# A change to a kernel

A Trainium2 kernel in raw Bass. Each change is traced through the code before it is run; then its result is given, and at the end why.

## The inputs

From the reference program:

~~~python
D_MODEL = 1024
BATCH = 1
SEQ = 512
DEPTH = 1
HEAD_DIM = 64
N_HEADS = D_MODEL // HEAD_DIM
NSA_HEADS = N_HEADS // 2
SWA_HEADS = N_HEADS - NSA_HEADS
NSA_KV = 2
NSA_GROUP = NSA_HEADS // NSA_KV
SWA_KV = 2
SWA_GROUP = SWA_HEADS // SWA_KV
MIX_WIDTH = (NSA_HEADS + SWA_HEADS) * HEAD_DIM
SWA_WINDOW = 128
NSA_WINDOW = 512
CMP_LEN = 32
CMP_STRIDE = 16
CMP_HIDDEN = 256
SLC_BLOCK = 64
SLC_TOPK = 16
NSA_BRANCHES = 3
BAND_QBLOCK = 128
SLC_QCHUNK = 64
D_FF = 2816
CONV_WIDTH = 3
ROPE_THETA = 10000.0
RMS_EPS = 1e-6
NEG = -1e30
BIG = 1e9
IN_SIZES = [
    NSA_HEADS * HEAD_DIM,
    NSA_KV * HEAD_DIM, NSA_KV * HEAD_DIM,
    NSA_KV * HEAD_DIM, NSA_KV * HEAD_DIM,
    NSA_KV * HEAD_DIM, NSA_KV * HEAD_DIM,
    NSA_HEADS * NSA_BRANCHES,
    SWA_HEADS * HEAD_DIM,
    SWA_KV * HEAD_DIM, SWA_KV * HEAD_DIM,
]
IN_WIDTH = int(sum(IN_SIZES))
IN_SPLITS = [int(v) for v in np.cumsum(IN_SIZES)[:-1]]
DEPTH_2 = 2
BLOCK_Q = 128
EPS = 1e-6
NEG_INF = -1e30
def setup_inputs(seed=0):
    out = dict(first_inputs(seed))
    for name, value in second_inputs(seed + 1).items():
        if name != "x":
            out[name + "_2"] = value
    return out
def setup_inputs(seed=0):
    import zlib
    import numpy as np
    out = dict(_drawn_inputs(seed))
    spreads = {}
    factors = {'swa_sinks': 6.745,
     'conv_b': 2.997,
     'l0_mla_q_a_norm_2': 8.0,
     'l0_mla_kv_a_norm_2': 2.849,
     'l0_mla_q_norm_2': 8.0,
     'l0_mla_k_norm_2': 8.0,
     'l1_fox_q_norm_2': 4.805,
     'l1_fox_k_norm_2': 5.897}
    for name, (base, spread) in spreads.items():
        noise = np.random.default_rng([zlib.crc32(name.encode()), seed]).standard_normal(out[name].shape)
        drawn = base * np.exp(spread * noise) if base else spread * noise
        out[name] = __import__('jax').numpy.asarray(drawn.astype(out[name].dtype))
    for name, factor in factors.items():
        out[name] = (out[name] * factor).astype(out[name].dtype)
    return out
~~~

## The kernel

This version passes the check below. Parts that the changes do not touch are left out, as marked.

~~~python
from contextlib import ExitStack
import concourse.bass as bass
from concourse import mybir
P = 128
SEQ = 512
D = 1024
NT = SEQ // P
KD = D // P
DFF = 2816
KF = DFF // P
HD = 64
EPS = 1e-6
NEG = -1e30
W = 512
SLAB = 1024
# ... lines 16 to 28 left out
AX = mybir.AxisListType
# ... lines 30 to 36 left out
        self.sem, self.n, self.base, self.before, self.newest = sem, 0, 0, 0, None
# ... lines 38 to 41 left out
    def done(self, sem, value):
        self.newest = (sem, value)
        return sem, 1
# ... lines 45 to 47 left out
        self.before, self.n = self.n, 0
# ... lines 49 to 52 left out
def build(nc, A, out):
    top = ExitStack()
    sems = {}
    def sem(name):
        name = shared.get(name, (name, 0))[0]
        if name not in sems:
            sems[name] = top.enter_context(nc.semaphore(name))
        return sems[name]
# ... lines 61 to 86 left out
    def at(name, value):
        name, start = shared.get(name, (name, 0))
        return sem(name), value + start
    def sb(name, shape, dt=F32, ctx=top):
        return ctx.enter_context(nc.sbuf_tensor(name, shape, dt))
    ps = top.enter_context(nc.psum_tensor("ps", [P, 8 * W], F32))
    def bank(b, n=W, at=0, rows=P):
        return ps[0:rows, b * W + at:b * W + at + n]
# ... lines 95 to 97 left out
    w_lo = sb("w_lo", [P, 4, SLAB], F32R)
# ... lines 99 to 101 left out
    ident = sb("ident", [P, P])
    ident_b = sb("ident_b", [P, P], BF16)
    causal = sb("causal", [P, P], BF16)
    strict = sb("strict", [P, P], BF16)
    band = sb("band", [P, P], BF16)
    ident_x = sb("ident_x", [P, P], BF16)
    causal_x = sb("causal_x", [P, P], BF16)
# ... lines 109 to 117 left out
    g_col = sb("g_col", [P, 4])
    rot = sb("rot", [P, 4 * ROPE])
    m_table = sb("m_table", [P, 2, 2, NT, ROPE])
    f_bias = sb("f_bias", [P, 16])
    k_rope = sb("k_rope", [P, NT, ROPE])
    ss = sb("ss", [P, 32])
    var = sb("var", [P, 32])
# ... lines 125 to 131 stand in the diff
    lay = ExitStack()
    xt_hi = sb("xt_hi", [P, KD, SEQ], F32R, lay)
    xt_lo = sb("xt_lo", [P, KD, SEQ], F32R, lay)
    lay.close()
    lay = ExitStack()
    q_st = sb("q_st", [P, 2, SEQ], F32, lay)
    prob = sb("prob", [P, 4, SEQ], F32, lay)
    prob_t = sb("prob_t", [P, 2, SEQ], F32, lay)
    sb_ln = sb("sb_ln", [P, 4, SEQ], F32, lay)
    lay.close()
    lay = ExitStack()
    sb("before_cat", [P, 8 * SEQ], F32, lay)
    cat_e = sb("cat_e", [P, NT, 8 * CMP], F32, lay)
    cat_t = sb("cat_t", [P, NT, 8 * CMP], F32, lay)
    lay.close()
    lay = ExitStack()
    x_hold = sb("x_hold", [P, 2 * KD, SEQ], F32, lay)
    u = ExitStack()
    hid_hi = sb("hid_hi", [P, KF, SEQ], F32R, u)
    hid_lo = sb("hid_lo", [P, KF, SEQ], F32R, u)
    u.close()
    u = ExitStack()
    qt1 = sb("qt1", [HD, 16, SEQ], F32, u)
    kt1 = sb("kt1", [HD, 8, SEQ], F32, u)
    vct = sb("vct", [HD, 2, SEQ], F32, u)
    v1 = sb("v1", [P, NT, 6 * HD], F32, u)
    o_ = ExitStack()
# ... lines 159 to 172 left out
    u.close()
    u = ExitStack()
    qm = sb("qm", [MQK, 8, SEQ], F32, u)
    qs = sb("qs", [HD, 8, SEQ], F32, u)
    ksb = sb("ksb", [HD, 8, SEQ], F32, u)
    v2 = sb("v2", [P, NT, D], F32, u)
    ckv_hi = sb("ckv_hi", [P, SEQ], F32R, u)
    ckv_lo = sb("ckv_lo", [P, SEQ], F32R, u)
    kk = ExitStack()
    km = sb("km", [MQK, 8, SEQ], F32, kk)
    kk.close()
    cq_hi = sb("cq_hi", [P, 2, SEQ], F32R, kk)
    cq_lo = sb("cq_lo", [P, 2, SEQ], F32R, kk)
    kk.close()
    u.close()
    u = ExitStack()
# ... lines 189 to 204 stand in the diff
    c_raw = sb("c_raw", [2 * KF, 4, P], F32, u)
    pe_raw = sb("pe_raw", [CMPS, 2, P], F32, u)
    pos_i = sb("pos_i", [P, NT], I32, u)
    pos_f = sb("pos_f", [P, NT], F32, u)
    inv_f = sb("inv_f", [P, ROPE // 2], F32, u)
    ang = sb("ang", [P, NT, ROPE // 2], F32, u)
    turn = sb("turn", [P, NT, ROPE // 2], F32, u)
# ... lines 212 to 215 left out
    u.close()
    u_hold = sb("u_hold", [P, 2 * KF * SEQ], F32, lay)
# ... lines 218 to 259 left out
    def sp_group(e, grp, slabs, stride=W):
# ... lines 261 to 264 left out
    def gain_load(e, n, wait=None):
# ... lines 266 to 290 left out
    def sp_ffn(e, up, down, wg, wu, off_u, wd, mid):
# ... lines 292 to 294 left out
        with e.Fori(0, 2) as c:
            slabs = down_slabs(wd, c * W)
# ... lines 297 to 299 left out
    def _(e):
        ph = phases
# ... lines 302 to 320 left out
        slabs = (two_kt(iw, 0, 416) + two_kt(iw, 416, W) + [[(0, cols(qw, 0, 384, slice(0, 2)))]] + two_kt(iw, 928, W)
# ... lines 322 to 342 left out
    def split_slab(e, grp, s, width):
        n = 4 * grp + s
        e.wait_ge(raw_full[s % 2], 64 * grp + 32 * (s // 2 + 1))
        free = n - 3
        wait_apart(e, slab_used, free)
        r = raw[:, s % 2, 0:width]
        e.tensor_scalar(w_hi[:, s, 0:width], r, 1.0, 0.0, ALU.mult, ALU.add).then_inc(split, 1)
        e.wait_ge(split, 2 * n + 1)
        e.tensor_tensor(w_lo[:, s, 0:width], r, w_hi[:, s, 0:width].bitcast(F32), ALU.subtract).then_inc(split, 1)
    def split_cols(e, grp, s, k, n):
# ... lines 353 to 358 left out
        e.tensor_scalar(view(w_hi[:, s, :]), view(raw[:, s % 2, :]), 1.0, 0.0, ALU.mult, ALU.add).then_inc(split, 1)
        e.wait_ge(split, 2 * m + 1)
        e.tensor_tensor(view(w_lo[:, s, :]), view(raw[:, s % 2, :]), view(w_hi[:, s, :].bitcast(F32)),
                        ALU.subtract).then_inc(split, 1)
    def split_all(e, phase, first=0, widths=(SLAB,) * 4):
        with e.Fori(first, phase.groups) as gi:
            for s in range(4):
                split_slab(e, gi + phase.g0, s, widths[s])
    def split_down(e, phase):
        with e.Fori(0, 2) as c:
            for q in range(3):
                for s in range(4):
                    split_slab(e, 3 * c + (phase.g0 + q), s, W if q == 2 and s >= 2 else SLAB)
    def prob_at(g, x):
        n = (4 - g % 4) * P
        if x == 0:
            a = (0, 512, 896, 1152)[g % 4]
            return tok[:, a:a + n]
        if g % 2 == 0:
            a = (1280, None, 1792)[g % 4]
# ... lines 379 to 393 stand in the diff
        def one_head(hd, hh):
            e.tensor_copy(q_st[0:rows, hh, :], q_src(hd)).then_inc(sem(f"{ph}_q"), 1)
        for hh in range(2):
            if before:
                e.wait_ge(*at(f"{before[0]}_qk", before[1] - 4 + 4 * hh))
            one_head(hh, hh)
        with e.Fori(1, iters) as j:
            for hh in range(2):
                e.wait_ge(*at(f"{ph}_qk", 8 * j + (4 * hh - 4)))
# ... lines 403 to 408 left out
    def _(e):
        consts = sem("consts")
        e.memset(ident[:, :], 0.0).then_inc(consts, 1)
        e.memset(one[:, :], 1.0).then_inc(consts, 1)
        for m in (causal, strict, band):
# ... lines 414 to 429 left out
        e.tensor_copy(ident_b[:, :], ident[:, :]).then_inc(consts, 1)
        ph = phases
# ... lines 432 to 435 left out
        stage_queries(e, "nsa", lambda hd: heads(qt1, hd if isinstance(hd, int) else hd % 8), HD, 8,
                      [at("in1_tpa", 13), at("in1_tpd", 13), (slab_used, 4 * (ph["cmp"].g0 + 2)), at("cat_s", 1)])
        stage_queries(e, "swa", lambda hd: heads(qt1, hd + 8), HD, 4, [], ("nsa", 64))
        split_all(e, ph["out1"])
        split_all(e, ph["up1"])
        split_down(e, ph["down1"])
        for n, slab0, slabs, k in IN2:
            for i in range(slab0, slab0 + slabs):
                split_cols(e, ph["in2"].g0 + i // 4, i % 4, k, n)
        stage_queries(e, "att2", lambda hd: heads(qm, hd), MQK, 4,
                      [at("in2_tpa", 12), at("in2_tpd", 15), (slab_used, 4 * ph["in2"].g0 + 19)])
        stage_queries(e, "stk", lambda hd: heads(qs, hd), HD, 4, [], ("att2", 32))
        split_all(e, ph["out2"])
        split_all(e, ph["up2"])
        split_down(e, ph["down2"])
        for s in range(4):
            split_cols(e, ph["in3"].g0, s, 2, W)
        e.memset(tri[:, :], 1.0).then_inc(consts, 1)
        e.memset(ones[:, :], 1.0).then_inc(consts, 1)
        e.memset(dk[:, :, :], 0.0).then_inc(consts, 1)
        e.wait_ge(consts, 20)
        sel(tri[:, :], ALU.is_ge, 0.0, 0, [[1, P]], -1)
        for s in range(4):
            split_cols(e, ph["in3"].g0 + 1, s, 2, 16)
        split_all(e, ph["in3"], 2)
        picks = sem("picks")
        for i, a in enumerate((8, 16, 64, 72, 80)):
# ... lines 463 to 469 stand in the diff
    def staged(name, c):
        return tok_b if name == "in2" and c == K0 else tok3
    def alternate(items, scale=None):
        return [(off, w, (dst, scale), "ad"[i % 2]) for i, (off, w, dst) in enumerate(items)]
    T_IN1 = [
        alternate([(64 * i, HD, qt1[:, i, :]) for i in range(8)]),
        alternate([(0, HD, kt1[:, 0, :]), (64, HD, kt1[:, 1, :]), (128, HD, vct[:, 0, :]), (192, HD, vct[:, 1, :]),
# ... lines 477 to 494 left out
    T_IN3 = [alternate([(P * i, P, (qf, kf)[c // 2][:, 4 * (c % 2) + i, :]) for i in range(4)],
# ... lines 496 to 525 left out
    def pe_project(e, name, chunks, plan, turns, tok_waits, xt, turn, hooks=None):
        g0 = phases[name].g0
        hooks = hooks or {}
        def tile(c, s, t):
            n, s0, slabs, ks, x_of = chunks[c]
# ... lines 531 to 548 left out
        def input_there(t):
            e.wait_ge(*at(f"{xt}_lo", 2 * t + 2))
# ... lines 551 to 609 left out
    def pe_to_xt(e, name, src, ready, t):
        e.wait_ge(*ready(t))
        for q in range(2):
            i = 2 * t + q
            if i >= 4 and name in ("n1", "x2"):
                e.wait_ge(*at(f"{name}_lo", i - 3))
# ... lines 616 to 645 left out
    def pe_slabs(e, name, c, s0, kts, x_of, hid=None):
        phase = phases[name]
        per = phase.groups // 2
        last = DOWN_KTS[-1][-1] if hid else KD - 1
        for s, kt in enumerate(kts, s0):
            e.wait_ge(split, 2 * (4 * (per * c + phase.g0) + s) + 2)
            if hid and c == 0:
                e.wait_ge(*at(f"{hid}_lo", 2 * (kt[-1] // 2) + 2))
# ... lines 654 to 692 left out
    def pe_up(e, name, xt, turn):
        g0 = phases[name].g0
# ... lines 695 to 711 left out
        for T, tiles in ((slice(0, SEQ // 2), 2), (slice(SEQ // 2, SEQ), 4)):
            e.wait_ge(*at(f"{xt}_lo", 2 * tiles))
# ... lines 714 to 728 left out
        return lambda kt: (ap3[:, kt, hd * HD:(hd + 1) * HD] if isinstance(hd, int)
                           else ap3[:, kt, bass.ds(hd * HD, HD)])
    def span(cfg, i):
        return (max(0, i - 1) if cfg["band"] else 0), i + 1
    def ahead(stage, j, k, last):
        if k < 8:
            stage(j, k)
        elif not last:
            stage(j + 1, k - 8)
    def turner(g, y):
        return "a" if y == 1 and g % 2 == 0 else "d"
    def is_turned(name, g, y):
        k = turner(g, y)
        n = sum(turner(gg, yy) == k for gg in range(g + 1) for yy in range(2) if (gg, yy) <= (g, y))
        return at(f"{name}_pt{k}", n)
    def turned_probs(cfg, g, y):
        i = 3 - g % 4
# ... lines 746 to 784 stand in the diff
                for s, v in cfg["banks"]:
# ... lines 786 to 806 stand in the diff
        def scores(j, k):
            hh, i = k // 4, 3 - k % 4
            k0, k1 = span(cfg, i)
            n = (k1 - k0) * P
            if k % 4 == 0:
                e.wait_ge(*at(f"{name}_q", 2 * j + (hh + 1)))
            o = bank(k % 4, n)
            e.matmul(o, q_st[0:cfg["dh"], hh, i * P:(i + 1) * P], cfg["k"](2 * j + hh)[:, k0 * P:k1 * P],
                     start=True, stop=False)
            last = k1 - k0 - 1
            if cfg["band"] and i > 0:
                e.matmul(bank(k % 4, P), ident_b[:, :], band[:, :], start=False, stop=False)
            e.matmul(bank(k % 4, P, last * P), ident_b[:, :], cfg["mask"][:, :], start=False, stop=True).then_inc(
                sem(f"{name}_qk"), 1)
        def turn_probs(j, k):
            k0, k1 = span(cfg, 3 - k % 4)
            e.wait_ge(*at(f"{name}_p", 8 * j + (k + 1)))
            for x in range(k1 - k0):
                m = e.transpose(bank(4 + k % 2, P, x * P), prob[:, k % 4, x * P:(x + 1) * P], ident[:, :])
            m.then_inc(sem(f"{name}_tp"), 1)
        def values(j, k):
            k0, k1 = span(cfg, 3 - k % 4)
            v = cfg["v"](2 * j + k // 4)
            e.wait_ge(*at(f"{name}_pt", 8 * j + (k + 1)))
            e.wait_ge(*at(f"{name}_ofree", 8 * j + (k + 1)))
            for x in range(k1 - k0):
                m = e.matmul(bank(6 + k % 2, HD), prob_t[:, k % 2, x * P:(x + 1) * P], v(k0 + x),
                             start=x == 0, stop=x == k1 - k0 - 1)
            m.then_inc(sem(f"{name}_pv"), 1)
# ... lines 836 to 895 left out
        g0 = phases["cmp"].g0
# ... lines 897 to 1019 left out
    def act_rstd(e, od, name, k, n, a=0, step=1):
# ... lines 1021 to 1079 left out
    def act_turned(e, od, name, plan, c):
        for i, (cc, (off, w, dst, kind), _, count) in enumerate(plan):
# ... lines 1082 to 1084 left out
            if kind == "s":
                e.activation(dst[0], bank(ODD[i % 4]), ACT.Copy).then_inc(*od.done(*at(f"{name}_tph", i + 1)))
            else:
                dst, scale = dst
                src = bank(ODD[i % 4], W, 0, w)
                if scale is None:
                    e.activation(dst, src, ACT.Copy).then_inc(*od.done(*at(f"{name}_tpa", count)))
                else:
                    e.activation(dst, src, ACT.Copy, scale=scale).then_inc(*od.done(*at(f"{name}_tpa", count)))
# ... lines 1094 to 1113 left out
    def act_up(e, od, name, conv_layer):
        g0 = phases[name].g0
        def chunk(gi, even):
            first = isinstance(gi, int) and gi == 0
            for j in range(4):
# ... lines 1119 to 1122 left out
                if conv_layer:
# ... lines 1124 to 1126 left out
                    scale, bias = tap(2), tap(3)
                    if not first:
                        wait_apart(e, *at(f"{name}_lo", 2 * gi + (j % 2 - 1)))
                    e.activation(half_u[:, 2 * (j % 2) + j // 2, :], bank((ODD, EVEN)[even][j]), ACT.Identity,
                                 scale=scale, bias=bias).then_inc(*od.done(*at(f"{name}_s", 4 * gi + (j + 1))))
# ... lines 1132 to 1139 left out
            for k in range(2):
                src = half_u[:, 2 * k + (0 if conv_layer else 1), :]
                high = hid_tile(hid_hi, 2 * gi + k)
                wait_apart(e, *at(f"{name}_h", 2 * gi + (k + 1)))
                e.activation(high, src, ACT.Copy).then_inc(*od.done(*at(f"{name}_hi", 2 * gi + (k + 1))))
# ... lines 1145 to 1162 left out
    def act_attend(e, od, cfg):
        name = cfg["name"]
        def probs(j, k):
            k0, k1 = span(cfg, 3 - k % 4)
            n = (k1 - k0) * P
            c, slot = k % 8, k % 4
            if cfg["band"]:
                its_sink = column(sink, 2 * j + k // 4)
                wait_apart(e, *at(f"{name}_nm", 8 * j + (k + 1)))
                e.activation(esink[:, c:c + 1], its_sink, ACT.Exp, bias=nmax[:, c:c + 1]).then_inc(*od.own())
            else:
                e.wait_ge(*at(f"{name}_nm", 8 * j + (k + 1)))
            e.activation(prob[:, slot, 0:n], bank(slot, n), ACT.Exp, bias=nmax[:, c:c + 1],
                         accum_out=den[:, c:c + 1]).then_inc(*od.done(*at(f"{name}_p", 8 * j + (k + 1))))
        def body(j, last):
            for k in range(1, 9):
                ahead(turned, j, k, last)
                ahead(probs, j, k + 3, last)
        def turned(j, k):
            k0, k1 = span(cfg, 3 - k % 4)
            n = (k1 - k0) * P
            e.wait_ge(*at(f"{name}_tp", 8 * j + (k + 1)))
            e.wait_ge(*at(f"{name}_pv", 8 * j + (k + 1)))
            e.activation(prob_t[:, k % 2, 0:n], bank(4 + k % 2, n), ACT.Copy).then_inc(
                *od.done(*at(f"{name}_pt", 8 * j + (k + 1))))
        steps(e, od, cfg, lambda: (probs(0, 0), probs(0, 1), probs(0, 2), turned(0, 0), probs(0, 3)), body,
              8 if cfg["band"] else 0)
    def act_pair_attend(e, od, cfg):
# ... lines 1191 to 1218 stand in the diff
            n = (4 - k % 4) * P
            e.wait_ge(*at(f"{name}_qk", 8 * j + (k + 1)))
            a = sb_ln[:, k % 4, 0:n]
            e.activation(a, bank(k % 4, n), ACT.Abs).then_inc(*od.own())
            e.wait_ge(*od.latest())
            e.activation(a, a, ACT.Exp, scale=-1.0).then_inc(*od.own())
            e.wait_ge(*od.latest())
            e.activation(a, a, ACT.Ln, bias=1.0).then_inc(*od.done(*at(f"{name}_ln", 8 * j + (k + 1))))
        def probs(j, k):
            n = (4 - k % 4) * P
            e.wait_ge(*at(f"{name}_w", 8 * j + (k + 1)))
            a = prob[:, k % 4, 0:n]
            e.activation(a, a, ACT.Exp).then_inc(*od.done(*at(f"{name}_p", 8 * j + (k + 1))))
        def fin(j, k):
            o = cfg["v"](2 * j + k // 4)(3 - k % 4)
            wait_apart(e, *at(f"{name}_pv", 8 * j + (k + 3)))
            e.activation(o, bank(6 + k % 2, HD), ACT.Copy).then_inc(*od.done(*at(f"{name}_ofree", 8 * j + (k + 3))))
# ... lines 1236 to 1250 left out
    def _(e):
        od = Order(sem("act_own"))
# ... lines 1253 to 1267 left out
        g0 = phases["in1"].g0
        def copy1(c):
            cp = sem("in1_copy")
            def put(t):
                last = 4 * c + t + 1
                if c in (0, 3):
                    e.activation(tok3[:, t, 0:W], bank(EVEN[t]), ACT.Copy, scale=0.125).then_inc(*od.done(cp, last))
                elif c == 1:
                    e.activation(tok3[:, t, 0:384], bank(EVEN[t], 384), ACT.Copy).then_inc(*od.own())
                    e.activation(v1[:, t, 0:P], bank(EVEN[t], P, 384), ACT.Copy).then_inc(*od.done(cp, last))
                else:
                    e.activation(tok3[:, t, 0:P], bank(EVEN[t], P), ACT.Copy).then_inc(*od.own())
                    if c == 2:
                        e.activation(gate[:, t, :], bank(EVEN[t], 24, 256), ACT.Exp, scale=-1.0).then_inc(*od.own())
                    v_at = P if c == 2 else 2 * P
                    e.activation(v1[:, t, v_at:v_at + P], bank(EVEN[t], P, P), ACT.Copy).then_inc(*od.done(cp, last))
            return put
        for c in range(5):
            act_copies(e, od, "in1", c, 4 * (g0 + c + 1), copy1(c), plan, True)
            act_turned(e, od, "in1", plan, c)
            if c == 2:
                for kv in range(2):
                    e.wait_ge(*at("cmp_raw", kv + 1))
                    e.activation(f_hi[:, kv, :, :], f_raw[:, kv, :, :], ACT.Copy).then_inc(
# ... lines 1292 to 1297 left out
        for i in range(2):
            e.wait_ge(*at("cat_e", i + 1))
            a = cat_e[:, 2 * i:2 * i + 2, :]
            e.activation(a, a, ACT.Exp).then_inc(*od.done(*at("cat_x", i + 1)))
        for i in range(2):
            e.wait_ge(*at("cat_tp", i + 1))
            e.activation(cat_t[:, 2 * i:2 * i + 2, :].rearrange("p a b -> p (a b)"), bank(6 + i), ACT.Copy).then_inc(
# ... lines 1305 to 1313 left out
        def copy2(c):
            cp = sem("in2_copy")
            def put(t):
                last = 4 * c + t + 1
                if c == 0:
                    e.activation(tok3[:, t, 0:384], bank(EVEN[t], 384), ACT.Copy).then_inc(*od.own())
                    e.activation(k_rope[:, t, :], bank(EVEN[t], ROPE, 384), ACT.Copy).then_inc(*od.own())
                    if t:
                        e.wait_ge(*od.latest())
                    e.activation(dump[:, 0:QR], bank(EVEN[t], QR), ACT.Square, accum_out=ss[:, t:t + 1]).then_inc(
                        *od.own())
                    e.activation(dump[:, QR:QR + KVR], bank(EVEN[t], KVR, QR), ACT.Square,
                                 accum_out=ss[:, 4 + t:5 + t]).then_inc(*od.done(cp, last))
                elif c in (SQ, SK):
                    e.activation(tok3[:, t, 0:W], bank(EVEN[t]), ACT.Copy, scale=0.125 if c == SQ else 1.0).then_inc(
                        *od.done(cp, last))
                elif c == SV:
                    e.activation(v2[:, t, W:D], bank(EVEN[t]), ACT.Copy).then_inc(*od.done(cp, last))
                elif c in (Q0, Q1):
                    e.activation(tok3[:, t, 0:384], bank(EVEN[t], 384), ACT.Copy).then_inc(*od.done(cp, last))
                    act_head_squares(e, od, "in2", HEAD_CHUNKS[c], t, tok3[:, t, 0:384])
                else:
                    rows = staged("in2", c)[:, t, 0:384].rearrange("p (h d) -> p h d", d=MQK)
                    kv = bank(EVEN[t]).rearrange("p (h d) -> p h d", d=P)
                    e.activation(rows[:, :, 0:HD], kv[:, :, 0:HD], ACT.Copy).then_inc(*od.own())
                    e.activation(rows[:, :, HD:MQK], k_rope[:, t, :].unsqueeze(1).broadcast_to([P, 4, ROPE]),
                                 ACT.Copy).then_inc(*od.own())
                    a = (c == K1) * 4 * HD
                    e.activation(v2[:, t, a:a + 4 * HD].rearrange("p (h d) -> p h d", d=HD), kv[:, :, HD:P],
                                 ACT.Copy).then_inc(*od.done(cp, last))
# ... lines 1344 to 1361 left out
        def copy3(c):
            cp = sem("in3_copy")
            def put(t):
                last = 4 * wide("in3", c) + t + 1
                if c < 5:
                    rows = tok3[:, t, :].rearrange("p (h d) -> p h d", d=HD)
                    e.activation(rows, bank(EVEN[t]).rearrange("p (h d) -> p h d", d=HD), ACT.Copy).then_inc(
                        *od.done(cp, last))
                    act_head_squares(e, od, "in3", FOX_CHUNKS[c], t, rows)
                else:
                    e.activation(v3[:, t, (c - 5) * W:(c - 4) * W], bank(EVEN[t]), ACT.Copy).then_inc(*od.done(cp, last))
# ... lines 1373 to 1392 left out
    def dve_refine(e, od, name, k, n, a=0, step=1):
# ... lines 1394 to 1401 left out
    def dve_rstd(e, od, name, k, n, count, a=0, step=1):
# ... lines 1403 to 1438 left out
    def dve_out(e, od, name, post_gain, norm, gain):
# ... lines 1440 to 1445 left out
        for p in range(2):
# ... lines 1447 to 1452 left out
            for t in pair:
                if name in POSTS:
                    a = 8 + 2 * t
                    for c in range(2):
                        e.scalar_tensor_tensor(out=y[:, c, :], in0=out_half(name, c, t), scalar=rstd[:, a:a + 1],
                                               in1=gains[:, post_gain % 2, c * W:(c + 1) * W], op0=ALU.mult,
                                               op1=ALU.mult).then_inc(*od.own())
                    e.wait_ge(*od.latest())
                    e.tensor_tensor(h[:, t, :], h[:, t, :], y.rearrange("p a b -> p (a b)"), ALU.add).then_inc(
                        *od.done(*at(f"{name}_res", t + 1)))
                    e.wait_ge(*od.latest())
                else:
                    out_done(e, name, 1, t)
                    e.tensor_tensor(h[:, t, W:D], out_half(name, 1, t), h[:, t, W:D], ALU.add).then_inc(
# ... lines 1467 to 1474 left out
    def dve_turned(e, od, name, plan, c):
        for i, (cc, (off, w, dst, kind), _, count) in enumerate(plan):
            if cc != c or kind == "a":
                continue
            if kind == "s":
                e.wait_ge(*at(f"{name}_tph", i + 1))
                e.tensor_tensor(dst[1], bank(ODD[i % 4]), dst[0].bitcast(F32), ALU.subtract).then_inc(
                    *od.done(*at(f"{name}_tpd", count)))
            else:
# ... lines 1484 to 1488 left out
                else:
                    e.tensor_scalar(dst, src, scale, None, ALU.mult).then_inc(*od.done(*at(f"{name}_tpd", count)))
    def swapped_halves(e, od, x, nh, half, cos, sin, room, done):
# ... lines 1492 to 1496 left out
        e.tensor_tensor(s4, v4[:, :, ::-1, :], sn, ALU.mult).then_inc(*od.own())
        e.wait_ge(*od.latest())
        e.tensor_tensor(v, v, cos.unsqueeze(1).broadcast_to([P, nh, 2 * half]), ALU.mult).then_inc(*od.own())
        e.wait_ge(*od.latest())
        e.tensor_tensor(v, v, s, ALU.add).then_inc(*done())
    def head_norms(e, od, name, c, nth, k, nh, dh, stride, after, between=None):
        def view(t):
            return staged(name, c)[:, t, 0:nh * stride].rearrange("p (h d) -> p h d", d=stride)[:, :, 0:dh]
        for t in range(NT):
# ... lines 1506 to 1508 left out
            e.tensor_reduce(ss[:, nh * t:nh * (t + 1)], s, AX.X, ALU.add).then_inc(*od.done(*at(f"{name}_red", i + 1)))
# ... lines 1510 to 1513 left out
        for t in range(NT):
            r = rstd[:, nh * t:nh * (t + 1)].unsqueeze(2).broadcast_to([P, nh, dh])
            if after is None:
                e.tensor_tensor(view(t), view(t), r, ALU.mult).then_inc(*od.done(*at(f"{name}_tok", 4 * nth + t + 1)))
                continue
            e.tensor_tensor(view(t), view(t), r, ALU.mult).then_inc(*od.own())
            e.wait_ge(*od.latest())
            after(t, view(t))
    def dve_up(e, od, name, conv_layer):
        g0 = phases[name].g0
        per = 4 if conv_layer else 0
        def chunk(gi, even):
            if conv_layer:
                for j in range(4):
# ... lines 1528 to 1531 left out
                    e.wait_ge(*at(f"{name}_s", 4 * gi + (j + 1)))
                    e.scalar_tensor_tensor(out=y[:, 1:], in0=bank((ODD, EVEN)[even][j], W - 1), scalar=tap(1),
                                           in1=y[:, 1:], op0=ALU.mult, op1=ALU.add).then_inc(*od.own())
                    e.wait_ge(*od.latest())
                    e.scalar_tensor_tensor(out=y[:, 2:], in0=bank((ODD, EVEN)[even][j], W - 2), scalar=tap(0),
                                           in1=y[:, 2:], op0=ALU.mult, op1=ALU.add).then_inc(
                        *od.done(*at(f"{name}_c", 4 * gi + (j + 1))))
                e.wait_ge(*od.latest())
                for k in range(2):
                    e.wait_ge(*at(f"{name}_g", 2 * gi + (k + 1)))
                    e.tensor_tensor(half_u[:, 2 * k, :], half_u[:, 2 * k, :], half_u[:, 2 * k + 1, :],
                                    ALU.mult).then_inc(*od.done(*at(f"{name}_h", 2 * gi + (k + 1))))
            else:
                for k in range(2):
                    e.wait_ge(*at(f"{name}_s", 2 * gi + (k + 1)))
                    if not (isinstance(gi, int) and gi == 0):
                        e.wait_ge(*at(f"{name}_lo", 2 * gi + (k - 1)))
# ... lines 1549 to 1552 left out
                    e.tensor_tensor(half_u[:, 2 * k + 1, :], bank((ODD, EVEN)[even][2 + k]), half_u[:, 2 * k, :],
                                    ALU.mult).then_inc(*od.done(*at(f"{name}_h", 2 * gi + (k + 1))))
            for k in range(2):
                e.wait_ge(*at(f"{name}_hi", 2 * gi + (k + 1)))
                src = half_u[:, 2 * k + (0 if conv_layer else 1), :]
                e.tensor_tensor(hid_tile(hid_lo, 2 * gi + k), src,
                                hid_tile(hid_hi, 2 * gi + k).bitcast(F32), ALU.subtract).then_inc(
# ... lines 1560 to 1566 left out
        od.newest = at(f"{name}_lo", 22)
    def dve_attend(e, od, cfg, fin_steps, per):
        name = cfg["name"]
        def maxima(j, k):
            k0, k1 = span(cfg, 3 - k % 4)
# ... lines 1572 to 1574 left out
            if cfg["band"]:
                op.then_inc(*od.own())
                e.wait_ge(*od.latest())
                op = e.tensor_tensor(nmax[:, c:c + 1], nmax[:, c:c + 1], column(neg_sink, 2 * j + k // 4), ALU.min)
            op.then_inc(*od.done(*at(f"{name}_nm", 8 * j + (k + 1))))
# ... lines 1580 to 1583 left out
        def fin(j, k):
# ... lines 1585 to 1587 left out
            if cfg["band"]:
                e.tensor_tensor(r, den[:, c:c + 1], esink[:, c:c + 1], ALU.add).then_inc(*od.own())
                e.wait_ge(*od.latest())
                e.reciprocal(r, r).then_inc(*od.own())
            else:
                e.reciprocal(r, den[:, c:c + 1]).then_inc(*od.own())
            e.wait_ge(*od.latest())
            fin_steps(j, k, r, *at(f"{name}_ofree", 8 * j + (k + 3)))
        def before():
            e.sem_inc(*at(f"{name}_ofree", 2))
            for k in range(4):
                maxima(0, k)
        steps(e, od, cfg, before, body, per)
# ... lines 1601 to 1635 stand in the diff
            n = (4 - k % 4) * P
            e.wait_ge(*at(f"{name}_ln", 8 * j + (k + 1)))
            sp, r, z = sb_ln[:, k % 4, 0:n], prob[:, k % 4, 0:n], bank(k % 4, n)
            e.scalar_tensor_tensor(out=sp, in0=z, scalar=0.0, in1=sp, op0=ALU.max, op1=ALU.add).then_inc(*od.own())
            e.wait_ge(*od.latest())
            e.tensor_tensor_scan(r[:, ::-1], one[:, 0:1].broadcast_to([P, n]), sp[:, ::-1], 0.0,
                                 ALU.mult, ALU.add).then_inc(*od.own())
            e.wait_ge(*od.latest())
            e.tensor_tensor(r, z, r, ALU.subtract).then_inc(*od.done(*at(f"{name}_w", 8 * j + (k + 1))))
        def body(j, last):
            for k in range(1, 9):
                ahead(weights, j, k + 2, last)
                ahead(turned, j, k, last)
        def turned(j, k):
            n = (4 - k % 4) * P
            e.wait_ge(*at(f"{name}_tp", 8 * j + (k + 1)))
            e.wait_ge(*at(f"{name}_pv", 8 * j + (k + 1)))
            e.tensor_copy(prob_t[:, k % 2, 0:n], bank(4 + k % 2, n)).then_inc(
                *od.done(*at(f"{name}_pt", 8 * j + (k + 1))))
        steps(e, od, cfg, lambda: (weights(0, 0), weights(0, 1), weights(0, 2), turned(0, 0)), body, 16)
    @block.vector
    def _(e):
        od = Order(sem("dve_own"))
# ... lines 1659 to 1661 left out
        e.tensor_scalar(neg_sink[:, :], sink[:, :], -1.0, None, ALU.mult).then_inc(*od.own())
        e.tensor_scalar(g_col[:, 2:3], g_col[:, 2:3], 0.125, None, ALU.mult).then_inc(*od.own())
        e.tensor_scalar(g_col[0:HD, 0:1], g_col[0:HD, 0:1], MQK ** -0.5, None, ALU.mult).then_inc(*od.own())
        e.tensor_scalar(g_mq[:, :], g_mq[:, :], MQK ** -0.5, None, ALU.mult).then_inc(*od.own())
# ... lines 1666 to 1671 left out
        for t in range(NT):
            e.tensor_scalar(ang[:, t, :], inv_f[:, :], pos_f[:, t:t + 1], None, ALU.mult).then_inc(*od.own())
        e.wait_ge(*od.latest())
        for k in range(2):
            e.tensor_scalar(turn[:, :, :], ang[:, :, :], 0.15915494309189535, 0.25 * k, ALU.mult, ALU.add).then_inc(
# ... lines 1677 to 1684 left out
            for part, src in ((TWO_PI_HI, ang), (TWO_PI_MID, red), (TWO_PI_LO, red)):
                e.scalar_tensor_tensor(out=red[:, :, :], in0=turn[:, :, :], scalar=-part, in1=src[:, :, :],
                                       op0=ALU.mult, op1=ALU.add).then_inc(*od.own())
                e.wait_ge(*od.latest())
            if k:
                e.tensor_scalar(red[:, :, :], red[:, :, :], 1.5707963267948966, None, ALU.add).then_inc(*od.own())
# ... lines 1691 to 1694 left out
        for i, g in enumerate((g_mq, g_mk)):
# ... lines 1696 to 1698 left out
            e.tensor_tensor(m_table[:, i, 0, :, :], m_cos[:, :, :], tail.unsqueeze(1).broadcast_to([P, NT, ROPE]),
                            ALU.mult).then_inc(*od.own())
            e.tensor_tensor(m_table[:, i, 1, :, :].rearrange("p t (a b) -> p t a b", a=2),
                            m_sin[:, :, :].rearrange("p t (a b) -> p t a b", a=2), swapped, ALU.mult).then_inc(*od.own())
# ... lines 1703 to 1722 left out
        def block_rows_low():
            for kv in range(2):
                e.wait_ge(*at("cmp_fh", kv + 1))
                e.tensor_tensor(f_lo[:, kv, :, :], f_raw[:, kv, :, :], f_hi[:, kv, :, :].bitcast(F32),
                                ALU.subtract).then_inc(*od.done(*at("cmp_f", kv + 1)))
        plan = t_plan(T_IN1)
        for c in range(5):
# ... lines 1730 to 1738 left out
            if c == 2:
                e.tensor_scalar(gate[:, :, :], gate[:, :, :], 1.0, None, ALU.add).then_inc(*od.own())
                e.wait_ge(*od.latest())
                e.reciprocal(gate[:, :, :], gate[:, :, :]).then_inc(*od.own())
# ... lines 1743 to 1763 left out
        for i, a in enumerate(halves):
            e.tensor_tensor(a, bank(4 + i).rearrange("p (t h c) -> p t h c", t=2, h=8),
                            c_add[:, 2 * i:2 * i + 2, :].unsqueeze(2).broadcast_to(shape), ALU.add).then_inc(*od.own())
            e.wait_ge(*od.latest())
            e.tensor_reduce(rows[i], a, AX.X, ALU.max).then_inc(*od.own())
            e.wait_ge(*od.latest())
            e.tensor_tensor(a, a, rows[i].unsqueeze(3).broadcast_to(shape), ALU.subtract).then_inc(
                *od.done(*at("cat_e", i + 1)))
        for i, a in enumerate(halves):
            e.wait_ge(*at("cat_x", i + 1))
            e.tensor_tensor(a, a, c_01[:, 2 * i:2 * i + 2, :].unsqueeze(2).broadcast_to(shape), ALU.mult).then_inc(
                *od.own())
            e.wait_ge(*od.latest())
            e.tensor_reduce(sums[i], a, AX.X, ALU.add).then_inc(*od.own())
# ... lines 1778 to 1780 left out
            e.reciprocal(sums[i], sums[i]).then_inc(*od.own())
            e.wait_ge(*od.latest())
            e.tensor_tensor(a, a, sums[i].unsqueeze(3).broadcast_to(shape), ALU.mult).then_inc(
                *od.done(*at("cat_p", i + 1)))
        for i in range(NT):
            e.wait_ge(*at("cat_o", i + 1))
            g_c = gate[:, i, :].rearrange("p (h b) -> p h b", b=3)[:, :, 0:1].broadcast_to([P, 8, HD])
            e.tensor_tensor(o1[:, i, 0:W].rearrange("p (h d) -> p h d", d=HD),
                            bank(4 + i).rearrange("p (h d) -> p h d", d=HD), g_c, ALU.mult).then_inc(
# ... lines 1790 to 1880 left out
def shape_constants():
    import numpy as np
    half = HD // 2
    inv = (np.float32(10000.0) ** (-np.arange(half, dtype=np.float32) / np.float32(half))).astype(np.float32)
# ... lines 1885 to 1904 left out
~~~

## The check

Each version is built for the chip and then run in the instruction-level simulator with its race detector on. The run must end, and the outputs must be finite and agree with the reference within bounds. A version can fail by a data race, a semaphore race, a deadlock, NaN or inf, wrong values, a read of memory that it has not written, or a refusal by the build. The simulator fills memory that was never written with NaN and refuses most reads of bytes that still belong to an earlier tile.

## Change 1, to the kernel above

~~~diff
--- before.py
+++ after.py
@@ -125,7 +125,8 @@
     rstd = sb("rstd", [P, 32])
     sq_a = sb("sq_a", [P, 32])
     nmax = sb("nmax", [P, 8])
-    den = sb("den", [P, 8])
+    den = sb("den", [P, 16])
+    inv = sb("inv", [P, 8])
     esink = sb("esink", [P, 8])
     dump = sb("dump", [P, D], BF16)
     rg = sb("rg", [P, 2])
@@ -189,16 +190,21 @@
     qf = sb("qf", [P, 8, SEQ], F32, u)
     kf = sb("kf", [P, 8, SEQ], F32, u)
     v3 = sb("v3", [P, NT, D], F32, u)
-    tri = sb("tri", [P, P], F32, u)
-    ones = sb("ones", [P, P], F32, u)
-    logf = sb("logf", [P, NT, 16], F32, u)
-    logit_t = sb("logit_t", [16, SEQ], F32, u)
-    decay = sb("decay", [P, NT, 16], F32, u)
-    dk = sb("dk", [P, NT, P], F32, u)
-    dk_b = sb("dk_b", [P, NT, 16], BF16, u)
     ck_t = sb("ck_t", [P, SEQ], BF16, u)
     pick8 = sb("pick8", [P, 8], F32, u)
     pick = sb("pick", [P, 8, P], BF16, u)
+    o_ = ExitStack()
+    tri = sb("tri", [P, P], F32, o_)
+    ones = sb("ones", [P, P], F32, o_)
+    logf = sb("logf", [P, NT, 16], F32, o_)
+    logit_t = sb("logit_t", [16, SEQ], F32, o_)
+    decay = sb("decay", [P, NT, 16], F32, o_)
+    dk = sb("dk", [P, NT, P], F32, o_)
+    dk_b = sb("dk_b", [P, NT, 16], BF16, o_)
+    o_.close()
+    inv_t = sb("inv_t", [P, 2, SEQ], F32, u)
+    o_sb = sb("o_sb", [P, 2, SEQ], F32, u)
+    inv_w = sb("inv_w", [P, 8, HD], F32, u)
     p_turn = sb("p_turn", [P, 2, 2, 13, P], F32, u)
     u.close()
     u = ExitStack()
@@ -379,15 +385,31 @@
             return tok[:, a:a + n]
         a = (None, 0, None, 384)[g % 4]
         return scratch[:, :, :].rearrange("p a n -> p (a n)")[:, a:a + n]
+    S_BANKS = ((0, 1), (2, 3), (7, 0), (1, 2), (3, 7))
+    def score_banks(g):
+        return S_BANKS[g % 5]
+    def scores_free(g):
+        a, b = score_banks(g)
+        return max(2 * (g - d) + x + 1 for d in (1, 2, 3) for x in range(2)
+                   if g >= d and score_banks(g - d)[x] in (a, b))
     def pool_pairs(e, name, pairs, slabs):
-        for g in range(4 * pairs):
-            if g in slabs:
-                split_slab(e, *slabs[g], SLAB)
-            e.wait_ge(*at(f"{name}_r", g + 1))
-            for x in range(2):
-                c = 2 * (g % 4) + x
-                e.tensor_scalar(prob_at(g, x), prob_at(g, x), den[:, c:c + 1], None, ALU.mult).then_inc(
-                    sem(f"{name}_w"), 1)
+        def widened(p):
+            e.wait_ge(*at(f"{name}_r", p + 1))
+            if p:
+                e.wait_ge(*at(f"{name}_t", 4 * p + 4))
+            e.tensor_copy(inv_w[:, :, :], inv[:, :].unsqueeze(2).broadcast_to([P, 8, HD])).then_inc(sem(f"{name}_iw"), 1)
+        widened(0)
+        for p in range(pairs):
+            if p + 1 < pairs:
+                widened(p + 1)
+            if p in slabs:
+                split_slab(e, *slabs[p], SLAB)
+            e.wait_ge(*at(f"{name}_x", p + 1))
+            e.tensor_scalar(xt_hi[:, p, :], o_sb[:, p % 2, :], 1.0, 0.0, ALU.mult, ALU.add).then_inc(
+                sem(f"{name}_hi"), 1)
+            e.wait_ge(*at(f"{name}_hi", p + 1))
+            e.tensor_tensor(xt_lo[:, p, :], o_sb[:, p % 2, :], xt_hi[:, p, :].bitcast(F32), ALU.subtract).then_inc(
+                sem(f"{name}_lo"), 1)
     def stage_queries(e, ph, q_src, rows, iters, ready, before=None):
         for s, v in ready:
             e.wait_ge(s, v)
@@ -463,7 +485,7 @@
             e.tensor_tensor(pick8[:, :], pick8[:, :] if i else ident[:, 0:8], ident[:, a:a + 8], ALU.add).then_inc(picks, 1)
             e.wait_ge(picks, i + 1)
         e.tensor_copy(pick[:, :, :], pick8[:, :].unsqueeze(2).broadcast_to([P, 8, P])).then_inc(picks, 1)
-        pool_pairs(e, "fox", 8, {2 + 5 * s: (ph["out3"].g0, s) for s in range(4)})
+        pool_pairs(e, "fox", 8, {s: (ph["out3"].g0, s) for s in range(4)})
         split_all(e, ph["out3"], 1)
         split_all(e, ph["up3"])
         split_down(e, ph["down3"])
@@ -746,39 +768,57 @@
         return cfg["p_turn"][:, g // 4 % 2, :, i:4 * i + 1:3, y * HD:(y + 1) * HD].rearrange("p x b n -> p b x n")
     def turned_bank(g, y):
         return bank(4 + y, (4 - g % 4) * P).rearrange("p (b x n) -> p b x n", x=2, n=HD)
+    def inverses_turned(cfg, p):
+        return at(f"{cfg['name']}_t", 4 * p + 8) if p < cfg["pairs"] - 1 else at(f"{cfg['name']}_ri", 1)
+    def turned_inverses(y):
+        return bank(4 + y, NT * HD, P)
     def pe_pair_attend(e, cfg):
         name, steps_all = cfg["name"], 4 * cfg["pairs"]
         def scores(g):
             if g >= 2:
-                e.wait_ge(*at(f"{name}_p", 2 * g - 2))
-            cfg["scores"](e, g // 4, 3 - g % 4, 2 * (g % 2)).then_inc(sem(f"{name}_s"), 1)
+                e.wait_ge(*at(f"{name}_p", scores_free(g)))
+            cfg["scores"](e, g // 4, 3 - g % 4, score_banks(g)).then_inc(sem(f"{name}_s"), 1)
         def turn_probs(g):
-            e.wait_ge(*at(f"{name}_w", 2 * g + 2))
+            e.wait_ge(*at(f"{name}_p", 2 * g + 2))
             if g:
                 for y in range(2):
                     e.wait_ge(*is_turned(name, g - 1, y))
+            if g >= 8 and g % 4 == 0:
+                e.wait_ge(*at(f"{name}_ra", g // 4 - 1))
+                e.wait_ge(*at(f"{name}_rd", g // 4 - 1))
             for kb in range(4 - g % 4):
                 for x in range(2):
                     for y in range(2):
                         r = slice(y * HD, (y + 1) * HD)
                         m = e.transpose(bank(4 + y, HD, (2 * kb + x) * HD), prob_at(g, x)[r, kb * P:(kb + 1) * P],
                                         ident[r, r])
+            if g >= 7 and g % 4 == 3:
+                m = turn_inverses(g // 4 - 1)
             m.then_inc(sem(f"{name}_t"), 1)
+        def turn_inverses(p):
+            e.wait_ge(*at(f"{name}_iw", p + 1))
+            for i in range(NT):
+                c = 2 * (3 - i)
+                for y in range(2):
+                    r = slice(y * HD, (y + 1) * HD)
+                    m = e.transpose(turned_inverses(y)[:, i * HD:(i + 1) * HD],
+                                    inv_w[r, c:c + 2, :].rearrange("p c n -> p (c n)"), ident[r, r])
+            return m
         def values(p):
-            e.wait_ge(*is_turned(name, 4 * p + 2, 1))
-            e.wait_ge(*is_turned(name, 4 * p + 3, 1))
-            if p >= 2:
-                e.wait_ge(*at(f"{name}_lo", p - 1))
+            for g in (4 * p + 2, 4 * p + 3):
+                for y in range(2):
+                    e.wait_ge(*is_turned(name, g, y))
+            if p:
+                e.wait_ge(*at(f"{name}_x", p))
             for kb in range(4):
                 for x in range(2):
-                    m = e.matmul(ps[x * HD:(x + 1) * HD, (6 + p % 2) * W + kb * P:(7 + p % 2) * W],
-                                 cfg["v"](p, x, kb),
+                    m = e.matmul(ps[x * HD:(x + 1) * HD, 6 * W + kb * P:7 * W], cfg["v"](p, x, kb),
                                  cfg["p_turn"][:, p % 2, x, 4 * kb:3 * kb + 4, :].rearrange("p b n -> p (b n)"),
                                  start=kb == 0, stop=kb == 3)
             m.then_inc(sem(f"{name}_o"), 1)
         for s, v in cfg["start"]:
             e.wait_ge(s, v)
-        for g in range(steps_all + 4):
+        for g in range(steps_all + 6):
             if g < steps_all:
                 scores(g)
             if g == 1:
@@ -786,21 +826,25 @@
                     e.wait_ge(s, v)
                 for _ in range(FILL):
                     e.matmul(bank(6), ident_b[:, :], dump[:, 0:W], start=True, stop=True)
-            if 3 <= g < steps_all + 3:
-                turn_probs(g - 3)
-            if g >= 7 and g % 4 == 3:
-                values((g - 7) // 4)
+            if 2 <= g < steps_all + 2:
+                turn_probs(g - 2)
+            if g == steps_all + 2:
+                for y in range(2):
+                    e.wait_ge(*is_turned(name, steps_all - 1, y))
+                turn_inverses(cfg["pairs"] - 1).then_inc(sem(f"{name}_ri"), 1)
+            if g >= 9 and g % 4 == 1:
+                values((g - 9) // 4)
     def fox_scores(e, p, i, b):
         n, last = (i + 1) * P, i * P
         halves = (slice(0, HD), slice(HD, P))
         for x, r in enumerate(halves):
-            e.matmul(bank(b + x, n), qf[r, p, i * P:(i + 1) * P], kf[r, p, 0:n], start=True, stop=False)
+            e.matmul(bank(b[x], n), qf[r, p, i * P:(i + 1) * P], kf[r, p, 0:n], start=True, stop=False)
         for x, r in enumerate(halves):
-            e.matmul(bank(b + x, n), pick[r, p, :], ck_t[r, 0:n], start=False, stop=False)
+            e.matmul(bank(b[x], n), pick[r, p, :], ck_t[r, 0:n], start=False, stop=False)
         for x, r in enumerate(halves):
-            e.matmul(bank(b + x, P, last), ident_b[r, :], causal[r, :], start=False, stop=False)
+            e.matmul(bank(b[x], P, last), ident_b[r, :], causal[r, :], start=False, stop=False)
         for x, r in enumerate(halves):
-            m = e.matmul(bank(b + x, P, last), ident_x[r, :], causal_x[r, :], start=False, stop=True)
+            m = e.matmul(bank(b[x], P, last), ident_x[r, :], causal_x[r, :], start=False, stop=True)
         return m
     def pe_attend(e, cfg):
         name, iters, look = cfg["name"], cfg["iters"], cfg["look"]
@@ -1191,28 +1235,31 @@
         name, steps_all = cfg["name"], 4 * cfg["pairs"]
         def probs(g):
             n = (4 - g % 4) * P
-            e.wait_ge(*at(f"{name}_nm", g + 1))
             for x in range(2):
-                c = 2 * (g % 4) + x
-                e.activation(prob_at(g, x), bank(2 * (g % 2) + x, n), ACT.Exp, bias=nmax[:, c:c + 1],
-                             accum_out=den[:, c:c + 1]).then_inc(*od.done(*at(f"{name}_p", 2 * g + x + 1)))
+                c, d = 2 * (g % 4) + x, 2 * (g % 8) + x
+                e.wait_ge(*at(f"{name}_nm", 2 * g + x + 1))
+                e.activation(prob_at(g, x), bank(score_banks(g)[x], n), ACT.Exp, bias=nmax[:, c:c + 1],
+                             accum_out=den[:, d:d + 1]).then_inc(*od.done(*at(f"{name}_p", 2 * g + x + 1)))
         def turned(g):
             for y in range(2):
                 if turner(g, y) == "a":
                     e.wait_ge(*at(f"{name}_t", g + 1))
                     e.activation(turned_probs(cfg, g, y), turned_bank(g, y), ACT.Copy).then_inc(
                         *od.done(*is_turned(name, g, y)))
-        def high(p):
-            e.wait_ge(*at(f"{name}_o", p + 1))
-            e.activation(xt_hi[:, cfg.get("k0", 0) + p, :], bank(6 + p % 2), ACT.Copy).then_inc(
-                *od.done(*at(f"{name}_hi", p + 1)))
-        for g in range(steps_all + 5):
-            if 4 <= g < steps_all + 4:
-                turned(g - 4)
+        def inverses(p):
+            e.wait_ge(*inverses_turned(cfg, p))
+            if p >= 2:
+                e.wait_ge(*at(f"{name}_x", p - 1))
+            e.activation(inv_t[:, p % 2, :].rearrange("p (i y n) -> p i y n", i=NT, y=2)[:, :, 1, :],
+                         turned_inverses(1).rearrange("p (i n) -> p i n", n=HD), ACT.Copy).then_inc(
+                *od.done(*at(f"{name}_ra", p + 1)))
+        for g in range(steps_all + 6):
+            if 2 <= g < steps_all + 2:
+                turned(g - 2)
+            if g >= 9 and g % 4 == 1:
+                inverses((g - 9) // 4)
             if g < steps_all:
                 probs(g)
-            if g >= 8 and g % 4 == 0:
-                high((g - 8) // 4)
     def act_stick(e, od, cfg):
         name = cfg["name"]
         def logs(j, k):
@@ -1601,35 +1648,52 @@
     def dve_pair_attend(e, od, cfg):
         name, steps_all = cfg["name"], 4 * cfg["pairs"]
         def maxima(g):
-            n, b, c = (4 - g % 4) * P, 2 * (g % 2), 2 * (g % 4)
+            n, c = (4 - g % 4) * P, 2 * (g % 4)
+            a, b = score_banks(g)
             e.wait_ge(*at(f"{name}_s", g + 1))
-            both = ps[:, b * W:(b + 2) * W].rearrange("p (x n) -> p x n", x=2)[:, :, 0:n]
-            e.tensor_reduce(nmax[:, c:c + 2], both, AX.X, ALU.max, negate=True).then_inc(
-                *od.done(*at(f"{name}_nm", g + 1)))
-        def inverses(g):
-            c = 2 * (g % 4)
-            e.wait_ge(*at(f"{name}_p", 2 * g + 2))
-            e.reciprocal(den[:, c:c + 2], den[:, c:c + 2]).then_inc(*od.done(*at(f"{name}_r", g + 1)))
+            if b == a + 1:
+                both = ps[:, a * W:(a + 2) * W].rearrange("p (x n) -> p x n", x=2)[:, :, 0:n]
+                e.tensor_reduce(nmax[:, c:c + 2], both, AX.X, ALU.max, negate=True).then_inc(sem(f"{name}_nm"), 2)
+                od.done(*at(f"{name}_nm", 2 * g + 2))
+            else:
+                for x in range(2):
+                    e.tensor_reduce(nmax[:, c + x:c + x + 1], bank((a, b)[x], n), AX.X, ALU.max, negate=True).then_inc(
+                        *od.done(*at(f"{name}_nm", 2 * g + x + 1)))
+        def inverses(p):
+            e.wait_ge(*at(f"{name}_p", 8 * p + 8))
+            if p:
+                e.wait_ge(*at(f"{name}_iw", p))
+            e.reciprocal(inv[:, :], den[:, 8 * (p % 2):8 * (p % 2) + 8]).then_inc(*od.done(*at(f"{name}_r", p + 1)))
         def turned(g):
             for y in range(2):
                 if turner(g, y) == "d":
                     e.wait_ge(*at(f"{name}_t", g + 1))
                     e.tensor_copy(turned_probs(cfg, g, y), turned_bank(g, y)).then_inc(
                         *od.done(*is_turned(name, g, y)))
-        def low(p):
-            e.wait_ge(*at(f"{name}_hi", p + 1))
-            k = cfg.get("k0", 0) + p
-            e.tensor_tensor(xt_lo[:, k, :], bank(6 + p % 2), xt_hi[:, k, :].bitcast(F32), ALU.subtract).then_inc(
-                *od.done(*at(f"{name}_lo", p + 1)))
-        for g in range(steps_all + 6):
-            if 4 <= g < steps_all + 4:
-                turned(g - 4)
+        def turned_inverse(p):
+            e.wait_ge(*inverses_turned(cfg, p))
+            e.tensor_copy(inv_t[:, p % 2, :].rearrange("p (i y n) -> p i y n", i=NT, y=2)[:, :, 0, :],
+                          turned_inverses(0).rearrange("p (i n) -> p i n", n=HD)).then_inc(
+                *od.done(*at(f"{name}_rd", p + 1)))
+        def scaled(p):
+            e.wait_ge(*at(f"{name}_o", p + 1))
+            e.wait_ge(*at(f"{name}_ra", p + 1))
+            e.wait_ge(*at(f"{name}_rd", p + 1))
+            if p >= 2:
+                e.wait_ge(*at(f"{name}_lo", p - 1))
+            e.tensor_tensor(o_sb[:, p % 2, :], bank(6), inv_t[:, p % 2, :], ALU.mult).then_inc(
+                *od.done(*at(f"{name}_x", p + 1)))
+        for g in range(steps_all + 7):
             if g < steps_all:
                 maxima(g)
-            if 1 <= g < steps_all + 1:
-                inverses(g - 1)
+            if g >= 4 and g % 4 == 0 and g <= steps_all:
+                inverses(g // 4 - 1)
+            if 2 <= g < steps_all + 2:
+                turned(g - 2)
             if g >= 9 and g % 4 == 1:
-                low((g - 9) // 4)
+                turned_inverse((g - 9) // 4)
+            if g >= 10 and g % 4 == 2:
+                scaled((g - 10) // 4)
     def dve_stick(e, od, cfg):
         name = cfg["name"]
         def weights(j, k):
~~~

### Trace

1. The diff in order.
 - `den` grows to 16 columns, `inv` [P, 8] is new.
 - `tri` to `dk_b` move to `o_`, closed, then `inv_t`, `o_sb`, `inv_w` take that place, `p_turn` after them.
 - `score_banks` rotates scores over banks 0, 1, 2, 3, 7; `scores_free` gives the `fox_p` value to wait for.
 - `pool_pairs` now widens `inv` to `inv_w` (`iw`) and splits `o_sb` to `xt_hi`/`xt_lo`.
 - `pe_pair_attend` transposes unnormalised probabilities and `inv_w` into columns 128 to 383 of banks 4 and 5; values use bank 6 only.
 - `fox_scores` takes a bank pair.
 - ACT copies bank 5's inverses (`ra`); DVE copies bank 4's (`rd`), scales bank 6 into `o_sb` (`x`), computes `inv` (`r`).

2. Space. In `u`: qf, kf, v3 49152 bytes, ck_t 1024, pick8 32, pick 2048, making 52256. Then inv_t 4096, o_sb 4096, inv_w 2048 and p_turn 26624: 89120. `u_hold` reserves 2*22*512*4 = 90112, so the overlay fits inside it. The `o_` tiles total 512+512+256+2048+256+2048+128 = 5760, under inv_t and part of o_sb. The permanent growth is 64 bytes.

3. Does `inv_t` overwrite live `dk` or `tri`? Its first write follows `fox_t` 8, counted by PE transposes issued after all of the decay work on PE; o_sb's first write follows `fox_o` 1. The decay code itself is left out. Nothing printed contradicts this order.

4. Score banks. g=2 uses (7,0): d=2 matches bank 0 and gives 1. g=3 (1,2): values 3 and 2, maximum 3. g=4 (3,7): 5 and 4, so 5. g=5 (0,1): 7 and 6, so 7. Every reused bank's last Exp is counted by `fox_p`, and that Exp itself waited for `nm`, so the maximum read is done too. Bank 7 is first written at g=2, after the `cfg["banks"]` waits at g=1.

5. `nm` counts: a paired reduction adds 2, a split one adds 1 twice, so after g it is 2g+2 either way; `probs` waits 2g+x+1. The Trainium skill speaks of compute increments of 1, without stating that the builder refuses 2; this remains a small doubt. nmax columns reused at g+4 are guarded because scores(g+4) waited for `fox_p` past 2g+2.

6. `den`: pair p uses half p%2. ACT writes g=8 after nm 17, which DVE issues after `inverses(0)` at its g=4. `inv`: `inverses(p)` waits `iw` p, the copy of the previous contents. `inv_w`: `widened(p)` waits `t` 4p+4, and `turn_probs(4p+3)` puts `turn_inverses(p-1)` before that increment. All three close.

7. Deadlock trial. DVE at g=4p+4 waits `fox_p` 8p+8, from ACT's probs(4p+3). ACT first needs `turned(4p+1)`'s predecessors, t from PE g=4p+3, which needs DVE turned(4p) at loop 4p+2. That is earlier. `iw` p comes from Pool iteration p-2, which needs scaled(p-3) at DVE loop 4p-2, and `t` 4p from PE loop 4p+1. Last trips: PE g=34 posts `ri`, ACT g=37 and DVE g=37 wait for it, values(7) runs at g=37, scaled(7) at DVE g=38, inside range(39). No cycle appears.

8. Layout. For i, c=2*(3-i) takes the two heads' inverses for g%4=3-i. Transposing [64, 128] puts x*64+n on partitions and the queries of half y in 64 columns. `inv_t` as (i, y, n) then matches bank 6's columns i*128+y*64+query. The values agree with the division they replace.

9. Are the inverse columns of banks 4 and 5 protected when rewritten? For a middle pair, p=1: transposes run in turn_probs(11). Before them turn_probs(8) waited `ra` 8//4-1 = 1 and `rd` 1, the reads of p=0. The pattern is that turn_probs(4p+4) waits `ra` and `rd` ≥ p. The last such wait is g=28: 28//4-1 = 6, meaning reads of p=5 are done. turn_probs(31) then writes p=6's inverses and raises `t` to 32.

10. The last pair takes another path. At loop g=34 PE has only `e.wait_ge(*is_turned(name, steps_all - 1, y))` for both y, then in `turn_inverses(7)` `e.wait_ge(*at(f"{name}_iw", p + 1))`, that is `iw` 8. It then writes the same columns 128 to 383 that hold p=6. Does either wait imply `ra` 7 and `rd` 7?

11. `is_turned(31, y)`: turner(31, y) is "d" for both y since 31 is odd. DVE loop g=33 runs `turned(g - 2)`, which is turned(31), and only afterwards `turned_inverse((g - 9) // 4)`, which is p=6. The increment PE waits for therefore precedes the read of bank 4. ACT's `inverses(6)` at its g=33 waits `t` 32 and `x` 5 and posts only `ra` 7; nothing for g=31 comes from ACT.

12. `iw` 8: Pool issues widened(7) at the start of its p=6 iteration, before its wait for `x` 7. It has waited `r` 8, `t` 32 and, in p=5, `x` 6. `r` 8 is posted by DVE at loop g=32, before turned_inverse(6). `ra` 7 and `rd` 7 reach another instruction only through scaled(6) at DVE g=34, whose `x` 7 Pool reads later. So the path does not close it.

13. Could values(6), issued by PE at g=33 after turn_probs(31), help? It waits is_turned(26), is_turned(27) and `x` 6; again no read of p=6's inverses. It only gives time: its matmuls may last until the reads end, but time is not an order. The skill page on PSUM says that TensorE writing while ScalarE or VectorE reads the same bank and quadrant is a collision the hardware does not arbitrate, and that semaphores must guard it.

14. Remaining places. p_turn: values(p-2) at PE loop 4p+1 precedes turn_probs(4p), whose `t` the copies wait for. prob buffers reused at g+4: ACT's even turned step already waited `t` past g+1. Bank 6: values(p) waits `x` p. o_sb: scaled(p) waits `lo` p-1. inv_t on ACT: waits `x` p-1. These close.

15. Weighing: one fault, certain by dependency on every schedule: PE's transposes of the last pair's inverses rewrite banks 4 and 5 with no order after ACT's and DVE's copies of pair 6. Values may still come out right through timing, yet a race detector that follows ordering should report it. The forecast is a data race on PSUM; the doubt is whether the detector judges by timing alone.

Verdict before the run: it fails with a data race (chance of passing: 10 in 100).

### Result

The version failed with a data race.

~~~text
PsumBankConflict: PSUM bank conflict (core 0): Activation READ(ps) and the earlier DVE READ(ps) both use PSUM bank 5, partitions 0-31, and nothing orders them: the earlier instruction is DVE instruction #1418 and engine Activation is only synchronized with DVE instructions through #1414.
Prior Instruction I-15838 : DVE TensorCopy wait:S[fox_t]>=8 out=[dt.float32@p_turn_set+3392:[[6656, 128], [1664, 2], [1, 64]]] in=[dt.float32@ps_set+2560:[[4096, 128], [1, 128]]]  update:S[fox_ptd]++1
Current Instruction I-12957 : ACT Activation wait:S[fox_t]>=8 out=[dt.float32@inv_t_set+64:[[1024, 128], [128, 4], [1, 64]]] in=[dt.float32@ps_set+2688:[[4096, 128], [1, 256]], 0, 1, 0] func=ActivationFunctionType.Copy  update:S[fox_ra]++1
~~~

## Trying a fix

No step saw this one; steps 9 to 12 looked at PE writes only. The current instruction is ACT's `inverses(0)`, reading bank 5 from ps+2688, 256 columns, after `fox_t` 8. The prior one is DVE's `turned(7)` for y=1: ps+2560, 128 columns, into p_turn+3392 (3328+64). PE's eighth `fox_t` increment frees both, and columns do not matter within a bank. The added ACT copy is the trigger, since `turner(7, 1)` is "d"; it recurs for pairs 0 to 6. ACT must first wait for `is_turned(name, 4 * p + 7, 1)`. Pair 7 needs none: PE waits for both copies of g=31 before `fox_ri`. Steps 10 to 12 found the other gap: PE's last `turn_inverses` also needs `ra` and `rd` 7, supplied here too.

~~~diff
--- before.py
+++ after.py
@@ -832,4 +832,6 @@
                 for y in range(2):
                     e.wait_ge(*is_turned(name, steps_all - 1, y))
+                e.wait_ge(*at(f"{name}_ra", cfg["pairs"] - 1))
+                e.wait_ge(*at(f"{name}_rd", cfg["pairs"] - 1))
                 turn_inverses(cfg["pairs"] - 1).then_inc(sem(f"{name}_ri"), 1)
             if g >= 9 and g % 4 == 1:
@@ -1249,4 +1251,6 @@
         def inverses(p):
             e.wait_ge(*inverses_turned(cfg, p))
+            if p < cfg["pairs"] - 1:
+                e.wait_ge(*is_turned(name, 4 * p + 7, 1))
             if p >= 2:
                 e.wait_ge(*at(f"{name}_x", p - 1))
~~~

ACT's bank 5 copy now follows DVE's, and `turn_probs(4p+8)` already waits for `ra` before DVE can touch bank 5 again. DVE reaches `turned(4p+7)` needing scores(4p+9), hence only Exp steps up to 4p+7, so no cycle forms. `ra` and `rd` 7 are posted at loop 33 without `ri`. No space or count changes. The remaining risk is a hidden fault in left-out code, such as waits on `fox_hi` or `fox_lo`, or the overlay. Chance of passing: 77 in 100.

The patched version passed the check.

The run confirms that no conflict or race is reported and the values hold; it was not run on a chip. The wait cures the fault and gives up ACT's overlap with DVE's copy. `turner` was another place. The `ra`/`rd` waits were never tested alone, so no run shows that they are needed; the code does. "needing scores(4p+9)" and "`turn_probs(4p+8)` already waits" fail for p = 6: with 32 steps neither exists, and DVE does not read bank 5 again in `dve_pair_attend`.

## Why change 1 failed

The deciding rule is in the message: two engines' accesses to one bank and quadrant that nothing orders conflict, read against read included; the Trainium skill's PSUM page says that such accesses collide when they happen at the same time, at any columns. The page reports wrong data and an error status from colliding reads, so on a chip the results can be wrong when the reads overlap.

In the first kernel only one engine read bank 5 in each step, and `is_turned` for the previous step held PE's next transposes.

The trace in hindsight. The outcome was reached by a wrong cause. Steps 9 to 13 decided it with PE's rewrite of the last pair's inverses; the run stopped at pair 0, two reads of bank 5.

Step 15's "one fault" is false: by the code there are at least two. Step 11 noted that DVE copies odd steps of y = 1, but this was never set against ACT's read of bank 5; step 14's "These close" did not list that pair.

The suspected second fault recounts correctly: neither `is_turned(31, y)` nor `iw` 8 implies `ra` 7 or `rd` 7. The patched version adds waits for both at 7. That race itself was not run.

Step 5's doubt is settled: the patched version keeps the increment of 2. Step 3 rested on left-out decay lines. Step 7 misnames one wait: ACT's `turned(4p+1)` waits for nothing, since y = 1 of odd steps is DVE's. ACT's last such wait is `t` 4p+1 from PE g=4p+2, which needs DVE's turned(4p-1) at loop 4p+1, so its finding of no cycle is not hurt.

To carry over. When a change parks new data in spare columns of a PSUM bank, list every engine that reads or writes that bank, and find the wait that orders each pair of accesses from different engines: in one quadrant an unordered pair conflicts, two reads included, even at disjoint columns.
